# A change to a kernel

A Trainium2 kernel in Tile for eight cores. Each change is traced through the code before it is run; then its result is given, and at the end why.

## The inputs

From the reference program:

~~~python
D_MODEL = 1024
BATCH = 1
SEQ = 1024
DEPTH = 1
HEAD_DIM = 64
FOX_HEADS = 8
NSA_HEADS = 8
NSA_KV_GROUPS = 2
NSA_REP = NSA_HEADS // NSA_KV_GROUPS
CMP_BLOCK = 32
CMP_STRIDE = 16
CMP_HIDDEN = 256
SLC_BLOCK = 64
SLC_TOPK = 16
WINDOW = 512
Q_BLOCK = 128
REL_BUCKETS = 32
REL_MAX_DIST = 128
D_FF = 4 * D_MODEL
RMS_EPS = 1e-6
NEG_INF = -1e30
FORCED_SCORE = 1e4
SCALE = HEAD_DIM ** -0.5
FOX_W = FOX_HEADS * HEAD_DIM
NSA_W = NSA_HEADS * HEAD_DIM
KV_W = NSA_KV_GROUPS * HEAD_DIM
IN_SPLITS = (FOX_W, FOX_W, FOX_W, FOX_HEADS,
             NSA_W, KV_W, KV_W, KV_W, KV_W, KV_W, KV_W, 3 * NSA_HEADS,
             D_MODEL, D_MODEL)
IN_WIDTH = sum(IN_SPLITS)
kernel_name = "hybrid_fox_nsa_gated_block"
_drawn_inputs = setup_float32
def setup_float32(seed: int = 0) -> dict:
    key = jax.random.key(0)
    ks = jax.random.split(key, 20)
    def w(k, shape, fan_in):
        return jax.random.normal(k, shape, jnp.float32) * fan_in ** -0.5
    def gain(k, shape):
        return 1.0 + 0.05 * jax.random.normal(k, shape, jnp.float32)
    nrm = lambda k, shape: jax.random.normal(k, shape, jnp.float32)
    L = DEPTH
    return {
        "x": nrm(ks[0], (BATCH, SEQ, D_MODEL)),
        "rel_bias_table": 0.5 * nrm(ks[1], (REL_BUCKETS, NSA_HEADS)),
        "g_attn": gain(ks[2], (L, D_MODEL)),
        "w_in": w(ks[3], (L, D_MODEL, IN_WIDTH), D_MODEL),
        "b_forget": 3.0 + 0.5 * nrm(ks[4], (L, FOX_HEADS)),
        "cmp_pe_k": 0.5 * nrm(ks[5], (L, CMP_BLOCK, HEAD_DIM)),
        "cmp_w1_k": w(ks[6], (L, CMP_BLOCK * HEAD_DIM, CMP_HIDDEN), CMP_BLOCK * HEAD_DIM),
        "cmp_w2_k": w(ks[7], (L, CMP_HIDDEN, HEAD_DIM), CMP_HIDDEN),
        "cmp_pe_v": 0.5 * nrm(ks[8], (L, CMP_BLOCK, HEAD_DIM)),
        "cmp_w1_v": w(ks[9], (L, CMP_BLOCK * HEAD_DIM, CMP_HIDDEN), CMP_BLOCK * HEAD_DIM),
        "cmp_w2_v": w(ks[10], (L, CMP_HIDDEN, HEAD_DIM), CMP_HIDDEN),
        "w_br_fox": w(ks[11], (L, FOX_W, D_MODEL), FOX_W),
        "w_br_nsa": w(ks[12], (L, NSA_W, D_MODEL), NSA_W),
        "w_out": w(ks[13], (L, D_MODEL, D_MODEL), D_MODEL),
        "g_mlp": gain(ks[14], (L, D_MODEL)),
        "w_ff1": w(ks[15], (L, D_MODEL, D_FF), D_MODEL),
        "w_ff2": w(ks[16], (L, D_FF, D_MODEL), D_FF),
        "g_final": gain(ks[17], (D_MODEL,)),
    }
def setup_float32(seed=0):
    import zlib
    import numpy as np
    out = dict(_drawn_inputs(seed))
    spreads = {}
    factors = {'g_attn': 3.498, 'cmp_pe_k': 7.772}
    for name, (base, spread) in spreads.items():
        noise = np.random.default_rng([zlib.crc32(name.encode()), seed]).standard_normal(out[name].shape)
        drawn = base * np.exp(spread * noise) if base else spread * noise
        out[name] = __import__('jax').numpy.asarray(drawn.astype(out[name].dtype))
    for name, factor in factors.items():
        out[name] = (out[name] * factor).astype(out[name].dtype)
    return out
def setup_inputs():
    return {k: jnp.asarray(v).astype(jnp.bfloat16) for k, v in setup_float32(0).items()}
~~~

## The kernel

This version passes the check below. Parts that the changes do not touch are left out, as marked.

~~~python
import contextlib
import math
import numpy as np
import ml_dtypes
import concourse.bass as bass
from concourse import mybir
from concourse.libnrt import PhysicalAddress, get_dma_mask_from_physical, logical_to_physical_core_id
F32 = mybir.dt.float32
BF = mybir.dt.bfloat16
AF = mybir.ActivationFunctionType
OP = mybir.AluOpType
AX = mybir.AxisListType.X
ALL = ("core_a", "core_b", "hbm")
GROUPS = [list(range(8))]
A2A = "R p S f -> S p R f"
EPS = 1e-6
NEG = -1e30
# ... lines 18 to 32 left out
def _constants():
# ... lines 34 to 42 left out
    ident = np.eye(128, dtype=np.float32)
    flip = ident[::-1].copy()
    causal = np.where(q[None, :] <= q[:, None], 0.0, NEG)
    edge = np.where(q[None, :] > q[:, None], 0.0, NEG)
    pack = np.concatenate([ident, flip, causal, edge], axis=1).astype(bf)
    tri = (q[:, None] <= q[None, :]).astype(np.float32)
    packf = np.concatenate([tri, np.ones((128, 128), np.float32)], axis=1).astype(bf)
    return oh.astype(bf), pack, packf
def kernel(tc, ins, outs):
    nc = tc.nc
    pinned = set()
    class Ordered:
        def __init__(self, engine):
            self.engine = engine
        def __getattr__(self, name):
            f = getattr(self.engine, name)
            def call(*a, **k):
                r = f(*a, **k)
                if self in pinned:
# ... lines 62 to 68 stand in the diff
    packf_d = nc.inline_tensor(packf_np, name="c_packf")
    line_d = nc.dram_tensor("bias_line", [1, NT], BF)
    SYNC = mybir.DependencyInfo(mybir.DependencyClass.Sync, mybir.DependencyReason.DATA)
    gate = [None]
    def load(out, in_):
        d = sp.dma_start(out=out, in_=in_)
        for after in gate[0] or ():
            tc.add_manual_dep(d.ins, after, SYNC, reason="loads behind the exchange")
        return d
    def a2a(out, in_, pattern):
        with tc.collective(replica_groups=GROUPS, shared_outs=[out], sems=1) as cc:
            inc = cc.remote_dma_broadcast_einops(out, in_, remote_sem=cc.sems[0], rearrange=pattern)
            gate[0] = [tc.keep_in_program_order(g.memset(flag[:], 0.0)).ins.name]
            cc.wait_inc(cc.sems[0], inc, acquire=[out])
# ... lines 83 to 86 left out
    def to_partner(out, in_, stream):
        with tc.collective(replica_groups=GROUPS, shared_outs=[out], sems=1, stream=stream) as cc:
# ... lines 89 to 91 left out
            gate[0] = [tc.keep_in_program_order(g.memset(flag[:], 0.0)).ins.name]
            cc.wait_inc(cc.sems[0], 16, acquire=[out])
    def to_first(outs_, ins_):
        k = len(outs_)
        with tc.collective(replica_groups=GROUPS, shared_outs=outs_, sems=k, stream="first") as cc:
# ... lines 97 to 106 left out
    with (
        tc.sbuf_pool(name="w", bufs=6) as wp,
        tc.sbuf_pool(name="c", bufs=1) as cp,
        tc.sbuf_pool(name="a", bufs=3) as ap_,
        tc.psum_pool(name="pS", bufs=2) as pS,
        tc.psum_pool(name="pT", bufs=2) as pT,
        tc.psum_pool(name="pM", bufs=1) as pM,
        tc.psum_pool(name="pF", bufs=1) as pF,
    ):
# ... lines 116 to 122 left out
        ep = es.enter_context(tc.sbuf_pool(name="e", bufs=1))
# ... lines 124 to 128 left out
        s.preload_act_table_set("natural_log_exp_and_others")
        v.memset(tbl[:], 1.0)
        sp.dma_start(out=x[:], in_=ins["x"][0])
        sp.dma_start(out=pack[:], in_=pack_d[:, :])
# ... lines 133 to 135 left out
        ident, flip, causal, edge = (pack[:, i * 128:(i + 1) * 128] for i in range(4))
# ... lines 137 to 142 left out
        sp.dma_start(out=ohx[:], in_=oh_d[:, :])
# ... lines 144 to 150 left out
        packf = ep.tile([128, 256], BF, name="packf")
        g.dma_start(out=packf[:], in_=packf_d[:, :])
# ... lines 153 to 159 left out
        g.dma_start(out=w2[:, 0, :, 0:64], in_=ins["cmp_w2_k"][0].rearrange("(k p) n -> p k n", p=128))
        g.dma_start(out=w2[:, 1, :, 0:64], in_=ins["cmp_w2_v"][0].rearrange("(k p) n -> p k n", p=128))
        flag = cp.tile([1, 1], F32, name="flag")
        eps = cp.tile([128, 1], F32, name="eps")
        v.memset(eps[:], EPS)
        one = cp.tile([128, 1], F32, name="one")
        v.memset(one[:], 1.0)
        send1 = ep.tile([128, 8, S1], BF, name="send1")
        v.memset(send1[64:128, :, 0:128], 0.0)
        v.memset(send1[:, :, 320:392], 1.0)
        send2 = ep.tile([128, 8, S2], BF, name="send2")
        g.memset(send2[:, :, 320:328], 1.0)
        R1z = ep.tile([128, 512], BF, name="R1z")
# ... lines 173 to 193 stand in the diff
        hid = cp.tile([128, 4, 128], BF, name="hid")
        VB = cp.tile([128, 128], BF, name="VB")
        chl = cp.tile([128, 8, 128], BF, name="chl")
        ident2 = cp.tile([128, 128], BF, name="ident2")
        v.tensor_scalar(out=ident2[:], in0=ident, scalar1=2.0, scalar2=None, op0=OP.mult)
        gT = pM.tile([128, 8], BF, name="M")
        pe.transpose(gT[:], gst[:], ident[0:8, 0:8])
        gcol = cp.tile([128, 8], F32, name="gcol")
        v.tensor_copy(out=gcol[:], in_=gT[:])
        lc = pM.tile([128, 16], F32, name="M")
        for j in range(16):
            pe.matmul(lc[:, j:j + 1], ohx[:, j * 128:(j + 1) * 128], tbl[:], start=True, stop=True)
        lcb = ep.tile([128, 16], BF, name="lcb")
        v.tensor_copy(out=lcb[:], in_=lc[:])
        lr = pM.tile([16, 128], BF, name="M")
        pe.transpose(lr[:], lcb[:], ident)
# ... lines 210 to 224 left out
        s.activation(out=rs[:], in_=ssq[:], func=AF.Ln, scale=1.0 / 1024, bias=eps[:])
        s.activation(out=rs[:], in_=rs[:], func=AF.Exp, scale=-0.5)
        dg = ep.tile([128, 2, 128], BF, name="dg")
        v.tensor_scalar(out=dg[:, 0, :], in0=ident, scalar1=rs[:], scalar2=None, op0=OP.mult)
        v.scalar_tensor_tensor(out=dg[:, 1, :], in0=ident, scalar=rs[:], in1=dg[:, 0, :], op0=OP.mult, op1=OP.subtract)
        hT = cp.tile([128, 8, 128], BF, name="hT")
        for h in range(2):
            xT = pT.tile([128, 4, 128], F32, name="T")
# ... lines 233 to 235 left out
            for k in range(0, 4, 2):
                c = slice(4 * h + k, 4 * h + k + 2)
                if h:
                    for j in (k, k + 1):
                        s.activation(out=hT[:, 4 + j, :], in_=xT[:, j, :], func=AF.Copy, scale=gcol[:, 4 + j:5 + j])
                else:
                    v.tensor_tensor(out=hT[:, c, :], in0=xT[:, k:k + 2, :], in1=gcol[:, c].unsqueeze(2).to_broadcast([128, 2, 128]), op=OP.mult)
        za = pS.tile([128, 6, 128], F32, name="S")
        zs = pM.tile([128, 280], F32, name="M")
        for k in range(8):
            for j, c in ((4, 512), (5, 768), (None, None), (0, 0), (1, 128), (2, 256), (3, 384)):
                if j is None:
# ... lines 248 to 252 left out
        def bc4(a):
            return a.unsqueeze(1).to_broadcast([a.shape[0], 4, a.shape[-1]])
        def halves():
            for e in range(2):
                yield e, slice(64 * e, 64 * e + 64), slice(4 * e, 4 * e + 4)
# ... lines 258 to 260 left out
        s.activation(out=send1[0:64, 0::2, 0:128], in_=za[0:64, 0:4, :], func=AF.Copy, scale=0.125)
        for e, hs, ds in halves():
            v.tensor_copy(out=send1[64:128, ds, 128:256], in_=bc4(kk[hs, 0, :]))
            v.tensor_copy(out=send1[0:64, ds, 128:256], in_=bc4(kk[hs, 1, :]))
        s.activation(out=send1[0:64, 1::2, 0:128], in_=za[64:128, 0:4, :], func=AF.Copy, scale=0.125)
        s.copy(out=send1[:, :, 386:389], in_=zs[:, 256:280].rearrange("p (h j) -> p h j", h=8))
        s.copy(out=vv[:], in_=zs[:, 0:256])
        for e, hs, ds in halves():
            g.tensor_copy(out=send1[:, ds, 256:320], in_=bc4(vv[:, 0, 64 * e:64 * e + 64]))
            v.tensor_copy(out=send1[:, ds, 321:385], in_=bc4(vv[:, 1, 64 * e:64 * e + 64]))
        v.tensor_tensor(out=send1[:, :, 389:392], in0=zs[:, 256:280].rearrange("p (h j) -> p h j", h=8), in1=send1[:, :, 386:389], op=OP.subtract)
        a2a(R1[:], send1[:], A2A)
        load(zfv[:, 4:8], win_[:, 4:8, 1024:1544])
        load(zfq, win_[:, :, 0:512])
        load(zkv, win_[:, :, 2056:2312])
        w1 = big(2, 16, 256)
        w1src = [ins[nm][0].rearrange("(h p d) n -> h d p n", h=2, d=64) for nm in ("cmp_w1_k", "cmp_w1_v")]
        for hh in range(2):
            load(w1[64 * hh:64 * hh + 64, 0], w1src[0][hh])
# ... lines 280 to 302 stand in the diff
        def load_ff1(j, h):
            load(wf1[j][:, :, 512 * h:512 * h + 512], f1[:, :, 1024 * j + 512 * h:1024 * j + 512 * h + 512])
# ... lines 305 to 310 stand in the diff
                for k in range(8):
                    pe.matmul(zk[:, j, :], zfk[:, k, 128 * j:128 * j + 128], hT[:, k, :], start=k == 0, stop=k == 7)
            zv = pF.tile([128, 512], F32, name="F")
            for k in range(4):
# ... lines 315 to 321 stand in the diff
                s.copy(out=kT[i][0:64, 1024:1040], in_=peT[64 * i:64 * i + 64, 0:16])
                s.copy(out=kT[i][64:128, 1024:1040], in_=peT[64 * i:64 * i + 64, 16:32])
            yield
            bT = pT.tile([128, 120], BF, name="T")
            pe.transpose(bT[:], BcT[:], ident[0:120, 0:120])
            s.copy(out=Bc[:], in_=bT[:])
            for k in range(4, 8):
                pe.matmul(zv[:], hT[:, k, :], zfv[:, k, 0:512], start=k == 0, stop=k == 7)
            s.copy(out=send2[:, :, 256:320], in_=zv[:].rearrange("p (h d) -> p h d", h=8))
            zf = pT.tile([128, 8], F32, name="T")
            for k in range(8):
                pe.matmul(zf[:], hT[:, k, :], zfv[:, k, 512:520], start=k == 0, stop=k == 7)
            u = ep.tile([128, 8], F32, name="u")
# ... lines 335 to 363 stand in the diff
            a2a(R2[:], send2[:], A2A)
            for hh in range(2):
                load(w1[64 * hh:64 * hh + 64, 1], w1src[1][hh])
            wg = []
            for j in range(2):
                t = big(8, 1024)
                for h in range(2):
                    load(t[:, :, 512 * h:512 * h + 512], win_[:, :, 2848 + 1024 * j + 512 * h:3360 + 1024 * j + 512 * h])
                wg.append(t)
            wbr = big(8, 1024)
            load(wbr[:, 0:4], ins["w_br_fox"][0].rearrange("(k p) n -> p k n", p=128))
            load(wbr[:, 4:8], ins["w_br_nsa"][0].rearrange("(k p) n -> p k n", p=128))
# ... lines 376 to 380 left out
            yield
        wl = []
        zg = z2_gen()
        oacc = cp.tile([128, 8, 64], F32, name="oacc")
        ocmp = cp.tile([128, 8, 64], F32, name="ocmp")
        so = cp.tile([128, 8, 128], BF, name="so")
        def biased(i, win):
            ops = [(i, 1, G[:, 128:256], True)]
            if i:
                ops.append((i - 1, 1, G[:, 0:128], True))
            if win and i >= 4:
                ops.append((i - 4, 1, edge, False))
            return ops
        def scores(S, q, K, b0, nb, extra):
            todo = [(c, min(4, nb - c), q, K(b0 + c, min(4, nb - c))) for c in range(0, nb, 4)]
            todo += [(b - b0, 1, flip if fl else ident, a) for b, _, a, fl in extra]
            todo.sort(key=lambda o: o[0] // 4)
            for n_, (c, n, a, b) in enumerate(todo):
# ... lines 399 to 412 stand in the diff
            for b in range(nb):
                pe.matmul(O, PT[:, b * 128:(b + 1) * 128], V(b0 + b), start=b == 0, stop=b == nb - 1)
# ... lines 415 to 509 stand in the diff
                t = pe.transpose(cT[:, r, :], chl[:, r, :], ident)
            v.tensor_copy(out=blk(Kf[64:128, :]), in_=cT[64:128])
            yield
        def compress():
            H = pF.tile([128, 4, 65], F32, name="F")
            for i in range(2):
                if i:
                    yield
                for hf in range(2):
                    for p in range(16):
                        t = pe.matmul(H[:, 2 * i + hf, :], w1[:, i, p, hf * 128:hf * 128 + 128], kT[i][:, p:p + 1025:16],
                                      start=p == 0, stop=p == 15)
            pec = cp.tile([128, 4, 1], F32, name="pec")
# ... lines 523 to 531 stand in the diff
                t = pe.matmul(ck[:, 0:64], w2[:, 0, hf, :], hid[:, hf, 0:64], start=hf == 0, stop=hf == 1)
            for hf in range(2):
                pe.matmul(ck[:, 64:128], hid[:, 2 + hf, :], w2[:, 1, hf, 0:64], start=hf == 0, stop=hf == 1)
            Kc = cp.tile([128, 64], BF, name="Kc")
            g.memset(Kc[64:128, :], 0.0)
            for a, b in ((Kc[0:64, :], 0), (VB[0:64, 0:64], 64), (VB[64:128, 64:128], 64)):
                v.tensor_scalar(out=a, in0=ck[0:64, b:b + 64], scalar1=0.5, scalar2=None, op0=OP.mult)
            yield
            S = pS.tile([128, 8, 64], F32, name="S")
            for i in range(8):
                t = pe.matmul(S[:, i, :], R1[:, i, 0:128], Kc[:], start=i == 0, stop=False)
                pe.matmul(S[:, i, :], flip, Bc[:, 56 - 8 * i:120 - 8 * i], start=False, stop=i == 7)
            m8 = cp.tile([128, 8, 1], F32, name="m8")
            v.tensor_reduce(out=m8[:], in_=S[:], axis=AX, op=OP.max)
# ... lines 546 to 566 stand in the diff
            v.tensor_tensor(out=ocmp[:], in0=O[:], in1=s8[:].to_broadcast([128, 8, 64]), op=OP.mult)
            g.tensor_tensor(out=so[:, :, 64:128], in0=oacc[:], in1=ocmp[:], op=OP.add)
            yield
        th = cp.tile([128, 16, 128], F32, name="th")
        def gates():
            for j in range(4):
                t = pF.tile([128, 4, 128], F32, name="F")
                w = wl[0][0][j // 2]
                for m in range(4):
                    c = ((j % 2) * 4 + m) * 128
                    for k in range(8):
                        pe.matmul(t[:, m, :], w[:, k, c:c + 128], hT[:, k, :], start=k == 0, stop=k == 7)
                    if m < 3:
# ... lines 580 to 623 stand in the diff
        for n in range(2):
            pe.matmul(X[n][:], ident2[:], x[:, 512 * n:512 * n + 512], start=True, stop=False)
        pinned.clear()
        wg, wbr, wo = wl[0]
        es.close()
        lp = es.enter_context(tc.sbuf_pool(name="l", bufs=1, reuse_waits="tile"))
        gfin = lp.tile([128, 1024], BF, name="gfin")
        g.dma_start(out=gfin[:], in_=ins["g_final"][:].partition_broadcast(128))
        gmlp = lp.tile([128, 1024], BF, name="gmlp")
        g.dma_start(out=gmlp[:], in_=ins["g_mlp"][0, :].partition_broadcast(128))
        R3 = lp.tile([128, 2, 8, 64], BF, name="R3")
        a2a(R3[:], so[:].rearrange("p s (a f) -> p s a f", a=2), "R p S a f -> S p a R f")
# ... lines 636 to 642 left out
        for a in range(2):
            oTp = (pF if a else pM).tile([128, 4, 128], BF, name="F" if a else "M")
            for b in range(4):
                pe.transpose(oTp[:, b, :], R3[:, a, 2 * b:2 * b + 2, :].rearrange("p h f -> p (h f)"), ident)
            (s.copy if a else v.tensor_copy)(out=oT[:, 4 * a:4 * a + 4, :], in_=oTp[:])
        mT = lp.tile([128, 8, 128], BF, name="mT")
        for hf in range(2):
            t = pS.tile([128, 8, 128], F32, name="S")
# ... lines 651 to 655 left out
            fs = slice(4 * hf, 4 * hf + 4)
            m1 = lp.tile([128, 4, 128], F32, name="rl", bufs=2)
            m2 = lp.tile([128, 4, 128], F32, name="rl", bufs=2)
            v.scalar_tensor_tensor(out=m1[:], in0=th[:, fs, :], scalar=1.0, in1=t[:, 0:4, :], op0=OP.add, op1=OP.mult)
            v.scalar_tensor_tensor(out=m2[:], in0=th[:, 8 + 4 * hf:12 + 4 * hf, :], scalar=1.0, in1=t[:, 4:8, :], op0=OP.add, op1=OP.mult)
            v.tensor_tensor(out=mT[:, fs, :], in0=m1[:], in1=m2[:], op=OP.add)
# ... lines 662 to 668 left out
        f0 = pS.tile([128, 4, 128], F32, name="S")
        pinned.add(pe)
        for n in range(2):
            x2T = (pF if n else pM).tile([128, 4, 128], BF, name="F" if n else "M")
            for q in range(2):
                c = slice(512 * n + 256 * q, 512 * n + 256 * q + 256)
                v.scalar_tensor_tensor(out=x2b[:, c], in0=X[n][:, 256 * q:256 * q + 256], scalar=0.5, in1=gmlp[:, c], op0=OP.mult, op1=OP.mult)
                for k in (2 * q, 2 * q + 1):
                    pe.transpose(x2T[:, k, :], x2b[:, 512 * n + k * 128:512 * n + k * 128 + 128], ident)
                s.copy(out=h2[:, 4 * n + 2 * q:4 * n + 2 * q + 2, :], in_=x2T[:, 2 * q:2 * q + 2, :])
# ... lines 679 to 681 left out
        pinned.clear()
        for n in range(2):
            s.activation(out=x2[:, 512 * n:512 * n + 512], in_=X[n][:], func=AF.Copy, scale=0.5)
        junk3 = hT[:].rearrange("p a b -> p (a b)")
        hp = lp.tile([128, 8, 128], BF, name="hp")
        to_partner(hp[:], h2[:], "rows")
# ... lines 688 to 694 left out
        v.tensor_scalar(out=r2[:], in0=ss2[:], scalar1=1.0 / 1024, scalar2=EPS, op0=OP.mult, op1=OP.add)
        v.reciprocal(out=r2[:], in_=r2[:])
        act = lp.tile([128, 2, 16, 128], BF, name="act")
        for i, h in enumerate((h2, hp)):
            for fg in range(4):
                t = f0 if i + fg == 0 else pT.tile([128, 4, 128], F32, name="T")
# ... lines 701 to 705 left out
                rl = lp.tile([128, 4, 128], F32, name="rl", bufs=2)
                s.activation(out=rl[:], in_=t[:], func=AF.Relu)
                if i == 1 and fg == 3:
                    tc.keep_in_program_order(s.preload_act_table_set("natural_log_exp_and_others"))
                v.tensor_tensor(out=act[:, i, 4 * fg:4 * fg + 4, :], in0=rl[:], in1=rl[:], op=OP.mult)
        def second(i):
            Y = pS.tile([128, 1024], F32, name="S")
# ... lines 713 to 720 left out
        s.copy(out=ys[:, 512:1024], in_=Y[:, 512:1024])
# ... lines 722 to 730 left out
        v.scalar_tensor_tensor(out=x2[:], in0=yr[:], scalar=r2[:], in1=x2[:], op0=OP.mult, op1=OP.add)
        Y = pS.tile([128, 1024], F32, name="S")
        Y2 = pS.tile([128, 1024], F32, name="S")
        for n, (a, b) in enumerate(parts):
# ... lines 735 to 737 left out
            v.scalar_tensor_tensor(out=x2[:, a:b], in0=y, scalar=r2[:], in1=x2[:, a:b], op0=OP.mult, op1=OP.add)
            s.activation(out=junk3[:, a:b], in_=x2[:, a:b], func=AF.Square, accum_out=ss3[:, n:n + 1])
            v.tensor_tensor(out=xg[:, a:b], in0=x2[:, a:b], in1=gfin[:, a:b], op=OP.mult)
            if n == 1:
                v.tensor_tensor(out=rf[:], in0=ss3[:, 0:1], in1=ss3[:, 1:2], op=OP.add)
                v.tensor_scalar(out=rf[:], in0=rf[:], scalar1=1.0 / 1024, scalar2=EPS, op0=OP.mult, op1=OP.add)
        s.activation(out=rf[:], in_=ss3[:, 2:3], func=AF.Ln, scale=1.0 / 1024, bias=rf[:])
        s.activation(out=rf[:], in_=rf[:], func=AF.Exp, scale=-0.5)
        o = [oT[:, 2 * n:2 * n + 2, :].rearrange("p a b -> p (a b)") for n in range(4)]
        for n in range(4):
            c = slice(256 * n, 256 * n + 256)
            if n % 2:
                s.activation(out=o[n], in_=xg[:, c], func=AF.Copy, scale=rf[:])
            else:
                v.tensor_scalar(out=o[n], in0=xg[:, c], scalar1=rf[:], scalar2=None, op0=OP.mult)
        to_first(every, o)
        out_ = outs[0][0].rearrange("(r p) f -> p r f", p=128)
        sp.dma_start(out=out_[:, 0, :], in_=oT[:].rearrange("p a b -> p (a b)"))
        for n in range(4):
            (s if n % 2 else sp).dma_start(out=out_[:, 1:8, 256 * n:256 * n + 256], in_=every[n])
        es.close()
~~~

## The check

Each version is built for the chip and then run in the instruction-level simulator with its race detector on. The run must end, and the outputs must be finite and agree with the reference within bounds. A version can fail by a data race, a semaphore race, a deadlock, NaN or inf, wrong values, a read of memory that it has not written, or a refusal by the build. The simulator fills memory that was never written with NaN and refuses most reads of bytes that still belong to an earlier tile. Tile gives a tile its slot at its first write; tiles of one tag take their slots in the order in which the code first writes them, while other ready work may be reordered; a deadlock over slots is found when the kernel is built. The race detector takes semaphore waits and drains, with what follows from them, as order. Queue order serves between TensorE's matmuls and transposes, except in the row-tile case below; on another engine it does not order a compute instruction's write after an earlier compute instruction's read, whatever the distance. It also counts as data races, when nothing orders them, two engines on one PSUM bank and 32-partition quadrant, reads included; two matmuls from different row tiles of one tiling mode into one bank and quadrant; and two Pool instructions in which different Q7 cores both read or both write the same 16 partitions, the cores being counted from each operand's start partition. A wait on an engine's compute instruction covers its earlier compute instructions. Most reads of SBUF or PSUM bytes last written under another tensor's name are refused, padding included.

## Change 1, to the kernel above

~~~diff
--- before.py
+++ after.py
@@ -62,7 +62,7 @@
                     tc.keep_in_program_order(r)
                 return r
             return call
-    v, s, g, pe, sp = Ordered(nc.vector), nc.scalar, nc.gpsimd, Ordered(nc.tensor), nc.sync
+    v, s, g, pe, sp = Ordered(nc.vector), Ordered(nc.scalar), nc.gpsimd, Ordered(nc.tensor), nc.sync
     oh_np, pack_np, packf_np = _constants()
     oh_d = nc.inline_tensor(oh_np, name="c_onehot")
     pack_d = nc.inline_tensor(pack_np, name="c_pack")
@@ -173,21 +173,14 @@
         v.memset(R1z[:], 0.0)
         R1 = cp.tile([128, 8, S1], BF, name="R1")
         R2 = cp.tile([128, 8, S2], BF, name="R2")
-        Qn = cp.tile([128, 1024], BF, name="Qn")
         Qf = cp.tile([128, 1024], BF, name="Qf")
         Kf = cp.tile([128, 1024], BF, name="Kf")
         Ks = cp.tile([128, 1024], BF, name="Ks")
-        Kw = cp.tile([128, 1024], BF, name="Kw")
         ones8 = cp.tile([128, 8], F32, name="ones8")
         v.memset(ones8[:], 1.0)
-        mm = cp.tile([128, 8, 128], BF, name="mm")
         v.memset(Ks[64:128, :], 0.0)
-        g.memset(Ks[64:65, :], 1.0)
-        v.memset(Kw[64:128, :], 0.0)
-        g.memset(Kw[96:97, :], 1.0)
         g.memset(Qf[64:128, :], 0.0)
         g.memset(Qf[64:96, :], 1.0)
-        v.memset(mm[:], 0.0)
         kT = [cp.tile([128, 1040], BF, name=f"kT{i}") for i in range(2)]
         for t in kT:
             g.memset(t[64:128, 1008:1024], 0.0)
@@ -280,23 +273,12 @@
         warm = pF.tile([128, 512], F32, name="F")
         for _ in range(11):
             pe.matmul(warm[:], R1z[:, 0:128], R1z[:], start=True, stop=True)
-        pinned.add(pe)
+        pinned.update((pe, v, s))
         g.memset(hid[:], 0.0)
         g.memset(VB[:], 0.0)
         g.memset(chl[:], 0.0)
-        g.memset(chl[:, :, 96], 1.0)
         def blk(t):
             return t.rearrange("p (r c) -> p r c", r=8)
-        for h in (slice(0, 4), slice(4, 8)):
-            c = slice(128 * h.start, 128 * h.stop)
-            v.tensor_copy(out=Ks[0:64, c].rearrange("p (r c) -> p r c", r=4), in_=R1[64:128, h, 128:256])
-            v.tensor_copy(out=Kw[0:64, c].rearrange("p (r c) -> p r c", r=4), in_=R1[0:64, h, 128:256])
-            v.tensor_copy(out=Qn[0:64, c].rearrange("p (r c) -> p r c", r=4), in_=R1[0:64, h, 0:128])
-        rx = cp.tile([128, 8, 3], F32, name="rx")
-        v.tensor_tensor(out=rx[:], in0=R1[:, :, 386:389], in1=R1[:, :, 389:392], op=OP.add)
-        s.activation(out=rx[:], in_=rx[:], func=AF.Exp, scale=-1.0)
-        v.tensor_scalar(out=rx[:], in0=rx[:], scalar1=1.0, scalar2=None, op0=OP.add)
-        v.reciprocal(out=rx[:], in_=rx[:])
         wf1, wf2 = [], []
         f1 = ins["w_ff1"][0].rearrange("(k p) n -> p k n", p=128)
         f2 = ins["w_ff2"][0].rearrange("(k p) n -> p k n", p=128)
@@ -305,6 +287,15 @@
         def load_ff2(j, h):
             load(wf2[j][:, 4 * h:4 * h + 4], f2[:, 8 * j + 4 * h:8 * j + 4 * h + 4, :])
         trif = cp.tile([128, 256], F32, name="trif")
+        rx = cp.tile([128, 8, 3], F32, name="rx")
+        def unpack1():
+            for h in (slice(0, 4), slice(4, 8)):
+                c = slice(128 * h.start, 128 * h.stop)
+                v.tensor_copy(out=Ks[0:64, c].rearrange("p (r c) -> p r c", r=4), in_=R1[64:128, h, 128:256])
+            v.tensor_tensor(out=rx[:], in0=R1[:, :, 386:389], in1=R1[:, :, 389:392], op=OP.add)
+            s.activation(out=rx[:], in_=rx[:], func=AF.Exp, scale=-1.0)
+            v.tensor_scalar(out=rx[:], in0=rx[:], scalar1=1.0, scalar2=None, op0=OP.add)
+            v.reciprocal(out=rx[:], in_=rx[:])
         def z2_gen():
             zk = pT.tile([128, 4, 128], F32, name="T")
             for j in range(4):
@@ -315,7 +306,7 @@
                 pe.matmul(zv[:], hT[:, k, :], zfv[:, k, 0:512], start=k == 0, stop=k == 7)
             for e, hs, ds in halves():
                 s.copy(out=send2[64:128, e::2, 0:128], in_=zk[hs, :, :])
-            tc.keep_in_program_order(s.copy(out=trif[:], in_=packf[:]))
+            s.copy(out=trif[:], in_=packf[:])
             peT = pT.tile([128, 32], BF, name="T")
             pe.transpose(peT[:], pes[:], ident[0:32, 0:32])
             for i in range(2):
@@ -335,29 +326,30 @@
             au = ep.tile([128, 8], F32, name="au")
             v.tensor_tensor(out=u[:], in0=zf[:], in1=bfb[:], op=OP.add)
             v.scalar_tensor_tensor(out=au[:], in0=u[:], scalar=-1.0, in1=u[:], op0=OP.mult, op1=OP.max)
+            v.tensor_scalar(out=u[:], in0=u[:], scalar1=0.0, scalar2=None, op0=OP.min)
+            yield
             s.activation(out=au[:], in_=au[:], func=AF.Exp, scale=-1.0)
             s.activation(out=au[:], in_=au[:], func=AF.Ln, bias=one[:])
-            v.scalar_tensor_tensor(out=u[:], in0=u[:], scalar=0.0, in1=au[:], op0=OP.min, op1=OP.subtract)
+            g.tensor_tensor(out=u[:], in0=u[:], in1=au[:], op=OP.subtract)
             for m in range(3):
-                v.tensor_copy(out=send2[:, :, 321 + m], in_=u[:])
+                g.tensor_copy(out=send2[:, :, 321 + m], in_=u[:])
                 if m < 2:
-                    v.tensor_tensor(out=u[:], in0=u[:], in1=send2[:, :, 321 + m], op=OP.subtract)
+                    g.tensor_tensor(out=u[:], in0=u[:], in1=send2[:, :, 321 + m], op=OP.subtract)
             yield
             zq = pF.tile([128, 4, 128], F32, name="F")
+            zc = pT.tile([128, 512], F32, name="T")
             for j in range(4):
                 for k in range(8):
                     pe.matmul(zq[:, j, :], zfq[:, k, 128 * j:128 * j + 128], hT[:, k, :], start=k == 0, stop=k == 7)
-            for e, hs, ds in halves():
-                s.activation(out=send2[0:64, e::2, 0:128], in_=zq[hs, :, :], func=AF.Copy, scale=0.125)
-            yield
-            zc = pT.tile([128, 512], F32, name="T")
             for j in range(2):
                 for k in range(8):
                     pe.matmul(zc[:, 128 * j:128 * j + 128], zkv[:, k, 128 * j:128 * j + 128], hT[:, k, :],
                               start=k == 0, stop=k == 7)
+            for e, hs, ds in halves():
+                s.activation(out=send2[0:64, e::2, 0:128], in_=zq[hs, :, :], func=AF.Copy, scale=0.125)
             cc_ = ep.tile([128, 2, 128], BF, name="cc_")
             s.copy(out=cc_[:], in_=zc[:, 0:256])
-            tc.keep_in_program_order(s.preload_act_table_set("exp_and_others"))
+            s.preload_act_table_set("exp_and_others")
             for e, hs, ds in halves():
                 g.tensor_copy(out=send2[0:64, ds, 128:256], in_=bc4(cc_[hs, 0, :]))
                 v.tensor_copy(out=send2[64:128, ds, 128:256], in_=bc4(cc_[hs, 1, :]))
@@ -399,14 +391,6 @@
                 first = n_ == 0 or todo[n_ - 1][0] // 4 != c // 4
                 last = n_ == len(todo) - 1 or todo[n_ + 1][0] // 4 != c // 4
                 pe.matmul(S[:, c * 128:(c + n) * 128], a, b, start=first, stop=last)
-        def scoresT(S, q, K, b0, nb, extra):
-            todo = [(b, K(b0 + b, 1), q) for b in range(nb)]
-            todo += [(b - b0, a, flip if fl else ident) for b, _, a, fl in extra]
-            todo.sort(key=lambda o: o[0])
-            for n_, (c, a, b) in enumerate(todo):
-                first = n_ == 0 or todo[n_ - 1][0] // 4 != c // 4
-                last = n_ == len(todo) - 1 or todo[n_ + 1][0] // 4 != c // 4
-                pe.matmul(S[:, c * 128:(c + 1) * 128], a, b, start=first, stop=last)
         def cols(t):
             return lambda b, n: t[:, b * 128:(b + n) * 128]
         def pv(O, PT, V, b0, nb):
@@ -415,95 +399,89 @@
         vs = lambda b: R1[:, b, 256:321]
         vw = lambda b: R1[:, b, 321:386]
         kw1 = lambda b, n: R1[:, b:b + n, 128:256]
-        def weights(q, K, b0, nb, extra):
-            PT = ap_.tile([128, 1024], BF, name="PT", bufs=4)
-            for c in range(0, nb, 4):
-                n = min(4, nb - c)
-                T = pT.tile([128, 512], F32, name="T")
-                scoresT(T[:], q, K, b0 + c, n, [e for e in extra if 0 <= e[0] - b0 - c < n])
-                s.activation(out=PT[:, c * 128:(c + n) * 128], in_=T[:, 0:n * 128], func=AF.Exp)
-                yield
-            return PT
-        def nsa(i):
-            q1 = R1[:, i, 0:128]
-            q2 = Qn[:, i * 128:(i + 1) * 128]
-            n0, b1 = i + 1, max(0, i - 4)
-            n1 = i + 1 - b1
-            if i < 4:
-                S = pS.tile([128, 1024], F32, name="S")
-                scores(S[:, 0:512], q1, cols(Ks), 0, n0, biased(i, False))
-                scores(S[:, 512:1024], q1, kw1, b1, n1, biased(i, True))
-                v.tensor_reduce(out=mm[:, i, 0:64:32], in_=S[:].rearrange("p (a n) -> p a n", a=2)[:, :, 0:n0 * 128], axis=AX, op=OP.max, negate=True)
-            else:
-                for a, (K, b, n) in enumerate(((cols(Ks), 0, n0), (kw1, b1, n1))):
-                    S = pS.tile([128, 1024], F32, name="S")
-                    scores(S[:], q1, K, b, n, biased(i, a == 1))
-                    v.tensor_reduce(out=mm[:, i, 32 * a:32 * a + 1], in_=S[:, 0:n * 128], axis=AX, op=OP.max, negate=True)
-                    if a == 0:
-                        yield
-            yield
-            t = (pF if 3 < i < 7 else pT).tile([128, 128], BF, name="F" if 3 < i < 7 else "T")
-            pe.transpose(t[:], mm[:, i, :], ident)
-            s.copy(out=Qn[64:128, i * 128:(i + 1) * 128], in_=t[0:64, :])
-            yield
-            P0 = yield from weights(q2, cols(Ks), 0, n0, biased(i, False))
-            P1 = yield from weights(q2, cols(Kw), b1, n1, biased(i, True))
+        def turned(w, n, on):
+            T = pT.tile([128, 1024], BF, name="T")
+            for b in range(n):
+                pe.transpose(T[:, b * 128:(b + 1) * 128], w[:, b * 128:(b + 1) * 128], ident)
+            WT = ap_.tile([128, 1024], BF, name="WT", bufs=4)
+            (s.copy if on is s else on.tensor_copy)(out=WT[:, 0:n * 128], in_=T[:, 0:n * 128])
+            return WT
+        half = {}
+        def combine(i, O):
+            ri = ap_.tile([128, 2, 1], F32, name="ri")
+            v.reciprocal(out=ri[:], in_=O[:, :, 64:65])
+            Ob = ap_.tile([128, 2, 64], F32, name="Ob")
+            v.tensor_tensor(out=Ob[:], in0=O[:, :, 0:64], in1=ri[:].to_broadcast([128, 2, 64]), op=OP.mult)
+            g.tensor_scalar(out=oacc[:, i, :], in0=Ob[:, 0, :], scalar1=rx[:, i, 1:2], scalar2=None, op0=OP.mult)
+            g.tensor_scalar(out=Ob[:, 1, :], in0=Ob[:, 1, :], scalar1=rx[:, i, 2:3], scalar2=None, op0=OP.mult)
+            g.tensor_tensor(out=oacc[:, i, :], in0=oacc[:, i, :], in1=Ob[:, 1, :], op=OP.add)
+        def small(i, on):
+            q1, n = R1[:, i, 0:128], i + 1
+            nm = ap_.tile([128, 2], F32, name="nm", bufs=4)
+            S = pS.tile([128, 2, 512], F32, name="S")
+            scores(S[:, 1, :], q1, kw1, 0, n, biased(i, True))
+            scores(S[:, 0, :], q1, cols(Ks), 0, n, biased(i, False))
+            v.tensor_reduce(out=nm[:], in_=S[:, :, 0:n * 128], axis=AX, op=OP.max, negate=True)
+            yield
+            W = ap_.tile([128, 1024], BF, name="W", bufs=4)
+            for a in range(2):
+                s.activation(out=W[:, a * n * 128:(a + 1) * n * 128], in_=S[:, a, 0:n * 128], func=AF.Exp, bias=nm[:, a:a + 1])
+            yield
+            WT = turned(W[:], 2 * n, on)
+            yield
             O = pM.tile([128, 2, 65], F32, name="M")
-            pv(O[:, 0, :], P0[:], vs, 0, n0)
-            pv(O[:, 1, :], P1[:], vw, b1, n1)
-            Ob = ap_.tile([128, 2, 65], F32, name="Ob")
-            s.copy(out=Ob[:], in_=O[:])
-            ri = ap_.tile([128, 2], F32, name="ri")
-            O = Ob
-            v.reciprocal(out=ri[:], in_=O[:, :, 64])
-            v.tensor_tensor(out=ri[:], in0=ri[:], in1=rx[:, i, 1:3], op=OP.mult)
-            v.tensor_scalar(out=oacc[:, i, :], in0=O[:, 0, 0:64], scalar1=ri[:, 0:1], scalar2=None, op0=OP.mult)
-            v.scalar_tensor_tensor(out=oacc[:, i, :], in0=O[:, 1, 0:64], scalar=ri[:, 1:2], in1=oacc[:, i, :], op0=OP.mult, op1=OP.add)
-        def fox(i):
-            q = Qf[:, i * 128:(i + 1) * 128]
-            n = i + 1
+            pv(O[:, 0, :], WT[:], vs, 0, n)
+            pv(O[:, 1, :], WT[:, n * 128:], vw, 0, n)
+            combine(i, O)
+        def large(i, kind, on):
+            b0 = max(0, i - 4) if kind == 1 else 0
+            n = i + 1 - b0
+            q = Qf[:, i * 128:(i + 1) * 128] if kind == 2 else R1[:, i, 0:128]
+            nm = ap_.tile([128, 1], F32, name="nm1", bufs=4)
             S = pS.tile([128, 1024], F32, name="S")
-            scores(S[:], q, cols(Kf), 0, n, [(i, 1, causal, False)])
-            v.tensor_reduce(out=mm[:, i, 96:97], in_=S[:, 0:n * 128], axis=AX, op=OP.max, negate=True)
-            yield
-            t = pT.tile([128, 128], BF, name="T")
-            pe.transpose(t[:], mm[:, i, :], ident)
-            s.copy(out=Qf[96:128, i * 128:(i + 1) * 128], in_=t[96:128, :])
-            yield
-            PT = yield from weights(q, cols(Kf), 0, n, [(i, 1, causal, False)])
-            O = pM.tile([128, 65], F32, name="M")
-            pv(O[:], PT[:], lambda b: R2[:, b, 256:321], 0, n)
-            Ob = ap_.tile([128, 65], F32, name="Ob1")
-            s.copy(out=Ob[:], in_=O[:])
-            ri = ap_.tile([128, 1], F32, name="ri1")
-            O = Ob
-            v.reciprocal(out=ri[:], in_=O[:, 64:65])
-            v.tensor_scalar(out=so[:, i, 0:64], in0=O[:, 0:64], scalar1=ri[:], scalar2=None, op0=OP.mult)
+            scores(S[:], q, (cols(Ks), kw1, cols(Kf))[kind], b0, n, [(i, 1, causal, False)] if kind == 2 else biased(i, kind == 1))
+            v.tensor_reduce(out=nm[:], in_=S[:, 0:n * 128], axis=AX, op=OP.max, negate=True)
+            yield
+            W = ap_.tile([128, 1024], BF, name="W", bufs=4)
+            s.activation(out=W[:, 0:n * 128], in_=S[:, 0:n * 128], func=AF.Exp, bias=nm[:])
+            yield
+            WT = turned(W[:], n, on)
+            half[i, kind] = WT
+            yield
+            if kind == 1:
+                O = pM.tile([128, 2, 65], F32, name="M")
+                pv(O[:, 0, :], half[i, 0][:], vs, 0, i + 1)
+                pv(O[:, 1, :], WT[:], vw, b0, n)
+                combine(i, O)
+            elif kind == 2:
+                O = pM.tile([128, 65], F32, name="M")
+                pv(O[:], WT[:], lambda b: R2[:, b, 256:321], 0, n)
+                ri = ap_.tile([128, 1], F32, name="ri1")
+                v.reciprocal(out=ri[:], in_=O[:, 64:65])
+                s.activation(out=so[:, i, 0:64], in_=O[:, 0:64], func=AF.Copy, scale=ri[:])
         def unpack2():
             lf = cp.tile([128, 8], F32, name="lf")
-            pinned.add(v)
-            v.tensor_tensor(out=lf[:], in0=R2[:, :, 322], in1=R2[:, :, 323], op=OP.add)
-            v.tensor_tensor(out=lf[:], in0=lf[:], in1=R2[:, :, 321], op=OP.add)
+            g.tensor_tensor(out=lf[:], in0=R2[:, :, 322], in1=R2[:, :, 323], op=OP.add)
+            g.tensor_tensor(out=lf[:], in0=lf[:], in1=R2[:, :, 321], op=OP.add)
             inc = cp.tile([128, 8], F32, name="inc")
             v.tensor_tensor_scan(out=inc[:], data0=ones8[:], data1=lf[:], initial=0.0, op0=OP.mult, op1=OP.add)
-            v.tensor_tensor(out=inc[:], in0=inc[:], in1=lf[:], op=OP.subtract)
-            cps = pF.tile([128, 8], F32, name="F")
-            g.tensor_copy(out=blk(Qf[0:64, :]), in_=R2[0:64, :, 0:128])
-            g.tensor_copy(out=blk(Kf[0:64, :]), in_=R2[64:128, :, 0:128])
-            for i in range(2):
-                hs = slice(64 * i, 64 * i + 64)
-                g.tensor_copy(out=blk(kT[i][0:64, 0:1024]), in_=R2[hs, :, 128:256])
-                g.tensor_copy(out=kT[i][64:128, 0:1008], in_=kT[i][0:64, 16:1024])
-            yield
+            g.tensor_tensor(out=inc[:], in0=inc[:], in1=lf[:], op=OP.subtract)
+            v.tensor_copy(out=blk(kT[0][0:64, 0:1024]), in_=R2[0:64, :, 128:256])
+            v.tensor_copy(out=kT[0][64:128, 0:1008], in_=kT[0][0:64, 16:1024])
+            s.copy(out=blk(kT[1][0:64, 0:1024]), in_=R2[64:128, :, 128:256])
+            v.tensor_copy(out=kT[1][64:128, 0:1008], in_=kT[1][0:64, 16:1024])
+            yield
+            cps = pT.tile([128, 8], F32, name="T")
             pe.matmul(cps[:], trif[:, 0:128], lf[:], start=True, stop=False)
             pe.matmul(cps[:], trif[:, 128:256], inc[:], start=False, stop=True)
             cn = cp.tile([128, 8], F32, name="cn")
-            v.tensor_scalar(out=cn[:], in0=cps[:], scalar1=-1.0, scalar2=None, op0=OP.mult)
+            s.activation(out=cn[:], in_=cps[:], func=AF.Copy, scale=-1.0)
             for m in range(3):
-                v.tensor_copy(out=chl[:, :, 64 + m], in_=cn[:])
+                g.tensor_copy(out=chl[:, :, 64 + m], in_=cn[:])
                 if m < 2:
-                    v.tensor_tensor(out=cn[:], in0=cn[:], in1=chl[:, :, 64 + m], op=OP.subtract)
-            pinned.remove(v)
+                    g.tensor_tensor(out=cn[:], in0=cn[:], in1=chl[:, :, 64 + m], op=OP.subtract)
+            g.tensor_copy(out=blk(Qf[0:64, :]), in_=R2[0:64, :, 0:128])
+            g.tensor_copy(out=blk(Kf[0:64, :]), in_=R2[64:128, :, 0:128])
             yield
             cT = pT.tile([128, 8, 128], BF, name="T")
             for r in range(8):
@@ -523,9 +501,11 @@
             v.tensor_copy(out=pec[:], in_=H[:, :, 64:65])
             hp = cp.tile([128, 4, 63], F32, name="hp")
             v.tensor_tensor(out=hp[:], in0=H[:, :, 0:63], in1=pec[:].to_broadcast([128, 4, 63]), op=OP.add)
+            yield
             he = cp.tile([128, 4, 63], F32, name="he")
             s.activation(out=he[:], in_=hp[:], func=AF.Tanh, scale=0.5)
-            v.scalar_tensor_tensor(out=hid[:, :, 0:63], in0=he[:], scalar=1.0, in1=hp[:], op0=OP.add, op1=OP.mult)
+            g.tensor_scalar(out=he[:], in0=he[:], scalar1=1.0, scalar2=None, op0=OP.add)
+            g.tensor_tensor(out=hid[:, :, 0:63], in0=he[:], in1=hp[:], op=OP.mult)
             yield
             ck = pT.tile([128, 128], F32, name="T")
             for hf in range(2):
@@ -546,21 +526,22 @@
             v.tensor_scalar(out=m8[:], in0=m8[:], scalar1=-1e29, scalar2=None, op0=OP.max)
             pc = cp.tile([128, 8, 64], F32, name="pc")
             v.tensor_tensor(out=pc[:], in0=S[:], in1=m8[:].to_broadcast([128, 8, 64]), op=OP.subtract)
+            yield
             pcb = cp.tile([128, 8, 64], BF, name="pcb")
             s.activation(out=pcb[:], in_=pc[:], func=AF.Exp)
             s8 = cp.tile([128, 8, 1], F32, name="s8")
-            v.tensor_reduce(out=s8[:], in_=pcb[:], axis=AX, op=OP.add)
-            v.tensor_scalar(out=s8[:], in0=s8[:], scalar1=1e-30, scalar2=None, op0=OP.max)
-            v.reciprocal(out=s8[:], in_=s8[:])
-            v.tensor_tensor(out=s8[:], in0=s8[:], in1=rx[:, :, 0:1], op=OP.mult)
             yield
             T = pT.tile([128, 4, 128], BF, name="T")
             pf = pcb[:].rearrange("p a b -> p (a b)")
             for b in range(4):
                 t = pe.transpose(T[:, b, :], pf[:, b * 128:(b + 1) * 128], ident)
-            PT = ap_.tile([128, 1024], BF, name="PT", bufs=4)
+            PT = ap_.tile([128, 1024], BF, name="WT", bufs=4)
             v.tensor_copy(out=PT[:, 0:512], in_=T[:].rearrange("p a b -> p (a b)"))
             yield
+            v.tensor_reduce(out=s8[:], in_=pcb[:], axis=AX, op=OP.add)
+            v.tensor_scalar(out=s8[:], in0=s8[:], scalar1=1e-30, scalar2=None, op0=OP.max)
+            v.reciprocal(out=s8[:], in_=s8[:])
+            g.tensor_tensor(out=s8[:], in0=s8[:], in1=rx[:, :, 0:1], op=OP.mult)
             O = pT.tile([128, 8, 64], F32, name="T")
             for b in range(4):
                 t = pe.matmul(O[:, 2 * b:2 * b + 2, :].rearrange("p a b -> p (a b)"), PT[:, b * 128:(b + 1) * 128], VB[:], start=b == 0, stop=b == 3)
@@ -580,44 +561,28 @@
                         yield
                 s.activation(out=th[:, 4 * j:4 * j + 4, :], in_=t[:], func=AF.Tanh, scale=0.5)
                 yield
-        units = [nsa(i) for i in range(8)] + [fox(i) for i in range(8)]
         cg, gg, ug = compress(), gates(), unpack2()
         def go(*steps):
             for u_ in steps:
-                next(units[u_] if isinstance(u_, int) else u_, None)
-        def turn(n, between, after):
-            i = n % 8
-            between = list(between)
-            for c in range(i // 4 + 1 if n >= 8 else 2 if i < 4 else i // 4 + 3):
-                go(n)
-                if c and between:
-                    go(between.pop(0))
-            go(*between)
-            if n < 15:
-                go(n + 1)
-            go(*after)
-            go(n)
+                next(u_, None)
+        units = [small(i, v) for i in range(4)]
+        for i in range(4, 8):
+            units += [large(i, 0, v), large(i, 1, s)]
+        units += [large(i, 2, v if i % 4 == 1 else s) for i in range(8)]
+        fill = {0: [zg], 1: [zg], 2: [zg], 5: [ug], 6: [ug, cg], 7: [ug], 8: [cg], 10: [cg], 11: [cg, gg], 12: [cg, gg], 13: [cg, gg],
+                14: [cg, gg], 15: [cg, gg, gg], 16: [gg, gg], 17: [gg, gg], 18: [gg, gg], 19: [gg]}
         go(zg)
+        unpack1()
         busy = pT.tile([128, 512], F32, name="T")
         for _ in range(3):
             pe.matmul(busy[:], R1z[:, 0:128], R1z[:], start=True, stop=True)
-        go(0, 1, 0)
-        turn(0, [2], [])
-        turn(1, [3], [zg])
-        turn(2, [zg], [zg, 4])
-        turn(3, [4, 5], [5])
-        turn(4, [6], [ug, 6])
-        turn(5, [ug, 7], [7])
-        turn(6, [cg, ug], [cg])
-        turn(7, [8, 9], [cg])
-        turn(8, [10], [gg])
-        turn(9, [cg, 11], [gg])
-        turn(10, [12], [gg])
-        turn(11, [cg, 13], [gg])
-        turn(12, [14], [gg])
-        turn(13, [cg, 15], [gg])
-        turn(14, [gg], [gg])
-        turn(15, [cg, gg], [])
+        go(units[0], units[1], units[0], units[1])
+        for n, u_ in enumerate(units):
+            go(u_)
+            go(*units[n + 2:n + 3])
+            go(*fill.get(n, ()))
+            go(u_)
+            go(*units[n + 2:n + 3])
         for _ in gg:
             pass
         X = (pT.tile([128, 512], F32, name="T"), pT.tile([128, 512], F32, name="T"))
~~~

### Trace

1. Hunks, in order.
   - `s` becomes `Ordered`.
   - Qn, Kw, mm and the Ks row-64 memset go.
   - `pinned.update((pe, v, s))`; the chl column-96 memset goes; the R1 copies into Ks and the rx computation move into `unpack1`.
   - In z2_gen, `u` is split, the subtractions move to Pool, a yield is added, and zq and zc share a step.
   - `scoresT`, `weights`, `nsa` and `fox` give way to `turned`, `combine`, `small` and `large` (new tags W, WT, nm, nm1).
   - unpack2 spreads over g, v and s, with cps in pT.
   - compress gets new yields and Pool ops.
   - The schedule is rewritten.

2. Step counts of generators. `small` and `large` each run scores, exp, `turned`, pv: four steps, the fourth being empty for kind 0, whose pv runs in the kind 1 unit. The opening `go(units[0], units[1], units[0], units[1])` brings both through exp. At n=0, u0 turns, u2 scores, fill, u0 runs pv, u2 runs exp. At n=11, u11 turns, u13 scores, fill `[cg, gg]`, u11 pv, u13 exp. At n=18 and 19 `units[n + 2:n + 3]` is empty. All 20 units finish.

3. zg: `go(zg)` takes it to its first yield; fill 0 ends after the new `op0=OP.min` line; fill 1 runs Exp, Ln and the Pool splits; fill 2 runs zq, zc and `a2a(R2[:], ...)`. So R2 is exchanged before fill 5 runs `ug`. ug: 5 copies, 6 cps and chl, 7 cT. Fox scores start with unit 12, issued at n=10, so Kf and Qf are written first.

4. cg: fill 6 H for i=0, 8 H for i=1 with pec and hp, 10 Tanh and hid, 11 ck, 12 S, 13 pcb, 14 T and PT, 15 s8, O, ocmp, so. oacc's last write is unit 11's `combine`, at n=11, ahead of fill 15. kT is copied at fill 5 before H reads it at fill 6.

5. Could slots deadlock with three engines pinned? pS has two slots of two banks. When u(n+2) scores, u(n+1) has passed its exp, so a slot is releasable. At fill 12 compress's S meets only u14's S as unread: two live. v reads compress's S within that step. At n=13, u15's S takes a slot whose readers stand earlier. Every release precedes the claim in code order.

6. pT, two banks: each `turned` T is `[128, 1024]` BF, 2048 bytes, one bank, copied out in the same step. zk, zf, zc, cps, cT, ck and compress's T and O are also consumed in their own step. pF: zv spans zg to fill 0, zq is at fill 2, H spans 6 to 8, and gates begin at 11, so one slot suffices. Moving cps to pT keeps it out of H's way. pM: each O is read in the step that writes it.

7. WT has four slots. `half[i, 0]` is held from unit m to m+1's pv; at most one more WT is live. Compress's PT is written at fill 14 and read at 15, with WT(15) between. W is written in one unit's exp and read when it turns, with two or three live of four. Ob and ri have three; the Pool readers of Ob stand earlier. Nothing waits on a later claim.

8. Numbers: does dropping stabiliser rows change scores? Formerly Ks row 64 met Qn. Now q is `R1[:, i, 0:128]`, whose rows 64–127 come from `v.memset(send1[64:128, :, 0:128], 0.0)`, so kw1's lower half and Ks's zeros add 0. For fox, Qf rows 64–95 are 1 and 96–127 are 0; Kf's lower rows come from chl, with only columns 64–66 nonzero. This gives q·k minus the prefix sum, as intended.

9. `nm` is the negated maximum and enters as `bias`, so exp lies in (0, 1] and the row sum is at least about 1: `ri` is finite. In `small`, a=0 uses Ks and vs, a=1 uses kw1 and vw. W packs at `a * n * 128`, and `WT[:, n * 128:]` starts the second half; with i=3, 8 blocks fill 1024 columns. `large` i=7, kind 1: b0=3, n=5. biased places block 3 (edge) at 0 and block 7 at 4, in the second bank with `first` recomputed. rx is 1/(1+exp(-g)) and `combine` multiplies columns 1 and 2, as before.

10. PSUM collisions. In `small`, s reads S only after v's reduce yields nm. In kind 2, `s.activation(... scale=ri[:])` follows v's reciprocal of the same bank through ri. PE's next write into a slot waits for its release. O's two groups share a bank, but the second starts after the first ends, so clearing bits harms nothing; the Trainium skill's PSUM page confines the loss to a group still accumulating.

11. Legality. New Pool operands are u, send2, R2, lf, inc, cn, chl, he, hp, hid, s8, Ob, oacc and rx, all SBUF; cps is read by s. Transposes give BF from BF into PSUM. Reduces write F32 outputs. No new VectorE pair starts in different quadrants: `tensor_tensor` operands all start at partition 0.

12. Does Pool's mixed partitioning race? The last chl copy covers 128 partitions (core 4 on 64–79), and `Kf[0:64]` reads `R2[64:128]`, with core 0 on 64–79. Between them there is no data edge in the printed lines. Taken literally, the check's rule about Pool cores could name this pair. The two touch different tensors with no common byte, and the kernel's opening `g.memset(send2[:, :, 320:328], 1.0)` beside `g.memset(Qf[64:128, :], 0.0)` has the same shape on the write side. That comparison does not show whether Tile adds a wait; the doubt stays open. The lf reads are ordered before Kf through v's scan and the cps chain.

13. Unwritten reads: W and WT are read only over `0:n * 128`, written in full. kT columns 1024–1040 come from zg's first step, and 1008–1023 of the lower half from `g.memset`. rx is written by `unpack1` before u0. No printed line still names Qn, Kw or mm; the omitted lines cannot be checked.

14. Space: removed 3 × 2 KiB plus small Ob1; added W, 4 × 2 KiB, and tiny nm. Growth is roughly 1.5 KiB; the total cannot be formed.

15. Pinned order across cores: v and s block on R2 in unpack2 only after zg's sends in code order, and all cores run the same order, so every send precedes its peers' wait.

16. Weighing: slots, values, reads and operands close. What remains is the Pool pair of step 12, possible rather than certain. The riskiest new access is v's and s's shared use of S and O, closed by nm and ri as data edges. A pass is the forecast.

Verdict before the run: it passes the check (chance of passing: 70 in 100).

### Result

The version passed the check.

## Why change 1 passed

A near version read memory that it had not written, or went out of bounds:

~~~text
concourse.bass_interp.WorkerFailure: Worker process crashed during simulation: 1 (exit code 1), 2 (exit code 1), 3 (exit code 1), 5 (exit code 1), 6 (exit code 1), 7 (exit code 1), 8 (exit code 1)
Worker 1 raised RuntimeError: Attempt to read data for sbuf tensor Kf_169 (id: 27) accessed memory that's partially uninitialized
(The other workers' errors are in this exception's `raised`, and on stderr.)
~~~

From that version to this one (the hunks that bear on the fault; 5 others are left out):

~~~diff
--- before.py
+++ after.py
@@ -465,20 +467,20 @@
             v.tensor_tensor_scan(out=inc[:], data0=ones8[:], data1=lf[:], initial=0.0, op0=OP.mult, op1=OP.add)
             g.tensor_tensor(out=inc[:], in0=inc[:], in1=lf[:], op=OP.subtract)
-            cps = pF.tile([128, 8], F32, name="F")
-            g.tensor_copy(out=blk(Qf[0:64, :]), in_=R2[0:64, :, 0:128])
-            g.tensor_copy(out=blk(Kf[0:64, :]), in_=R2[64:128, :, 0:128])
-            for i in range(2):
-                hs = slice(64 * i, 64 * i + 64)
-                g.tensor_copy(out=blk(kT[i][0:64, 0:1024]), in_=R2[hs, :, 128:256])
-                g.tensor_copy(out=kT[i][64:128, 0:1008], in_=kT[i][0:64, 16:1024])
-            yield
+            v.tensor_copy(out=blk(kT[0][0:64, 0:1024]), in_=R2[0:64, :, 128:256])
+            v.tensor_copy(out=kT[0][64:128, 0:1008], in_=kT[0][0:64, 16:1024])
+            s.copy(out=blk(kT[1][0:64, 0:1024]), in_=R2[64:128, :, 128:256])
+            v.tensor_copy(out=kT[1][64:128, 0:1008], in_=kT[1][0:64, 16:1024])
+            yield
+            cps = pT.tile([128, 8], F32, name="T")
             pe.matmul(cps[:], trif[:, 0:128], lf[:], start=True, stop=False)
             pe.matmul(cps[:], trif[:, 128:256], inc[:], start=False, stop=True)
             cn = cp.tile([128, 8], F32, name="cn")
-            v.tensor_scalar(out=cn[:], in0=cps[:], scalar1=-1.0, scalar2=None, op0=OP.mult)
+            s.activation(out=cn[:], in_=cps[:], func=AF.Copy, scale=-1.0)
             for m in range(3):
                 g.tensor_copy(out=chl[:, :, 64 + m], in_=cn[:])
                 if m < 2:
                     g.tensor_tensor(out=cn[:], in0=cn[:], in1=chl[:, :, 64 + m], op=OP.subtract)
+            g.tensor_copy(out=blk(Qf[0:64, :]), in_=R2[0:64, :, 0:128])
+            g.tensor_copy(out=blk(Kf[0:64, :]), in_=R2[64:128, :, 0:128])
             yield
             cT = pT.tile([128, 8, 128], BF, name="T")
@@ -564,7 +569,7 @@
         for i in range(4, 8):
             units += [large(i, 0, v), large(i, 1, s)]
-        units += [large(i, 2, s if i % 2 else v) for i in range(8)]
-        fill = {1: [zg], 3: [zg], 5: [zg], 7: [ug], 8: [ug], 9: [cg], 10: [ug], 11: [cg], 12: [cg], 13: [cg, gg], 14: [gg, gg], 15: [cg, gg, gg],
-                16: [gg, gg], 17: [cg, gg], 18: [gg, gg], 19: [cg, gg]}
+        units += [large(i, 2, v if i % 4 == 1 else s) for i in range(8)]
+        fill = {0: [zg], 1: [zg], 2: [zg], 5: [ug], 6: [ug, cg], 7: [ug], 8: [cg], 10: [cg], 11: [cg, gg], 12: [cg, gg], 13: [cg, gg],
+                14: [cg, gg], 15: [cg, gg, gg], 16: [gg, gg], 17: [gg, gg], 18: [gg, gg], 19: [gg]}
         go(zg)
         unpack1()
~~~

Unit 12, the first fox unit, is where this could most easily break. `units` holds 4 `small` and 8 `large` entries before it, and the loop issues its scores at n=10 by the first `go(*units[n + 2:n + 3])`, ahead of `fill[10]`. Those scores read all 128 partitions of Kf. `v.tensor_copy(out=blk(Kf[64:128, :]), in_=cT[64:128])` stands in the third step of `unpack2`.

The passing `fill` runs `ug` at 5, 6 and 7. Kf[0:64] is thus written at fill 6 and Kf[64:128] at fill 7, both before n=10. R2 is ready for this, because `zg` runs `a2a(R2[:], ...)` at fill 2.

The near version ran `ug` at 7, 8 and 10. Its first step wrote Kf[0:64], but the third came after unit 12's scores in code order. Tile records dependencies from what the code has already written, so the scores had no writer of Kf[64:128] to wait for. The message, "sbuf tensor Kf_169 ... partially uninitialized", fits: one half was written, the other was not. The message does not name the reading instruction; in the printed lines only the scores of the fox units read Kf, and with the loop as printed unit 12's are the only ones issued before that third step.

The deciding rule is the order of the code's generator steps, together with the check's refusal of unwritten reads.

The trace in hindsight. Step 3 decided it: `ug` at fills 5, 6 and 7 stands before unit 12, "issued at n=10", so Kf and Qf are written. Step 16 ranks the shared S and O as riskiest, although the near version broke on the order in step 3.

One count is off. Step 7 has W with "two or three live of four"; in code order two are live, since u(n) has been turned before u(n+2) reaches its exp. Step 11's list of new Pool operands leaves out `au`, which is in SBUF too.

Step 12's doubt about the Pool pair is settled for this check only: no race was reported. Its last sentence is too strong: `g` is not `Ordered` and the Kf copy takes no data from the cps chain, so only code order, which Tile need not keep there, puts the lf reads first. On a chip it is not run. Steps 13 and 14 rest partly on left-out lines: other uses of the removed names, and the space total.

To carry over. When generator steps are rescheduled by a table, count at which trip each buffer's last writing step runs and at which trip its first reader is issued, prefetched units included. Check every partition range of the buffer separately, as with Kf[0:64] and Kf[64:128].
